# A change to a kernel

A Trainium2 kernel in raw Bass. Each change is traced through the code before it is run; then its result is given, and at the end why.

## The inputs

From the reference program:

~~~python
D_MODEL = 1024
BATCH = 1
SEQ = 256
DEPTH = 2
GRID_W = 64
N_Q_HEADS = 8
N_KV_HEADS = 2
HEAD_DIM = 64
Q_BLOCK = 128
ROPE_THETA = 10000.0
ATTN_WIDTH = N_Q_HEADS * HEAD_DIM
KV_WIDTH = N_KV_HEADS * HEAD_DIM
SGU_GROUPS = 8
SGU_WIDTH = 512
SGU_GROUP_DIM = SGU_WIDTH // SGU_GROUPS
SGU_CHUNK = 128
Q_END = ATTN_WIDTH
K_END = Q_END + KV_WIDTH
V_END = K_END + KV_WIDTH
Z_END = V_END + 2 * SGU_WIDTH
GA_END = Z_END + D_MODEL
IN_COLS = GA_END + D_MODEL
N_EXPERTS = 64
TOP_K = 8
N_GROUPS = 8
TOPK_GROUPS = 4
EXPERT_FF = 256
SHARED_FF = 256
ROUTED_SCALE = 2.5
MOE_BLOCK = 128
ALPHA = (2 * DEPTH) ** 0.25
BETA = (8 * DEPTH) ** -0.25
CTX_LEN = 256
N_MIXERS = 2
N_ATT = (DEPTH + 1) // 2
N_RWKV = DEPTH // 2
ATT_Q_HEADS = D_MODEL // HEAD_DIM
ATT_KV_HEADS = ATT_Q_HEADS // 4
ATT_GROUP = ATT_Q_HEADS // ATT_KV_HEADS
WINDOW = 128
BLOCK = 128
ROPE_BASE = 10000.0
RWKV_HEADS = D_MODEL // HEAD_DIM
DECAY_LORA = 64
ICLR_LORA = 64
GATE_LORA = 128
D_FF = 4 * D_MODEL
def setup_inputs(seed=0):
    out = dict(first_inputs(seed))
    for name, value in second_inputs(seed + 1).items():
        if name != "x":
            out[name + "_2"] = value
    return out
def setup_inputs(seed=0):
    import zlib
    import numpy as np
    out = dict(_drawn_inputs(seed))
    spreads = {}
    factors = {'q_scale': 8.0,
     'k_scale': 8.0,
     'sgu_ln_g': 8.0,
     'sgu_ln_b': 8.0,
     'b_spatial': 8.0,
     'w_branch_a': 2.785,
     'att_q_gain_2': 8.0,
     'att_k_gain_2': 8.0,
     'att_sink_2': 8.0,
     'rwkv_w1_2': 5.009,
     'rwkv_w2_2': 4.826,
     'rwkv_gn_g_2': 2.769,
     'rwkv_gn_b_2': 28.036}
    for name, (base, spread) in spreads.items():
        noise = np.random.default_rng([zlib.crc32(name.encode()), seed]).standard_normal(out[name].shape)
        drawn = base * np.exp(spread * noise) if base else spread * noise
        out[name] = jnp.asarray(drawn.astype(out[name].dtype))
    for name, factor in factors.items():
        out[name] = (out[name] * factor).astype(out[name].dtype)
    return out
~~~

## The kernel

This version passes the check below. Parts that the changes do not touch are left out, as marked.

~~~python
import math
from itertools import chain, groupby
from contextlib import ExitStack
import numpy as np
import concourse.bass as bass
from concourse import mybir
from concourse.alu_op_type import AluOpType as ALU
ACT = mybir.ActivationFunctionType
F32 = mybir.dt.float32
F32R = mybir.dt.float32r
AX = mybir.AxisListType.X
ALPHA = 4.0 ** 0.25
# ... lines 13 to 45 left out
        self.sem, self.at, self.n = sem, at, 0
    def __call__(self, key=None, by=1):
# ... lines 48 to 57 left out
        self.tiles, self.of = tiles, {}
        self.restart()
    def restart(self):
        self.freed, self.turn, self.among = [() for _ in self.tiles], 0, range(8)
    def take(self, key, *freed):
        i = self.among[self.turn % len(self.among)]
        self.turn += 1
        return self.hold(i, key, *freed)
    def hold(self, i, key, *freed):
        old, self.freed[i], self.of[key] = self.freed[i], freed, self.tiles[i]
# ... lines 68 to 70 left out
        self.places, self.tiles, self.landed, self.of, self.at = places, tiles, landed, {}, {}
# ... lines 72 to 74 left out
    def take(self, key, used):
        i = self.turn % self.size
        self.turn = i + 1
        old, self.used[i], self.of[key], self.at[key] = self.used[i], used, self.tiles[i], self.places[i]
        return i, self.tiles[i], old
# ... lines 80 to 91 left out
    def act(self, out, in_, func, key=None, bias=0.0, scale=1.0, accum=None):
        more = {} if accum is None else {"accum_out": accum}
        self.e.wait_ge(*self.done.now())
        self.e.activation(out, in_, func, bias=bias, scale=scale, **more).then_inc(*self.done(key))
    def cp(self, out, in_, key=None):
        self.act(out, in_, ACT.Copy, key)
    def fma(self, out, in_, scale, bias, key=None):
        self.act(out, in_, ACT.Identity, key, bias=bias, scale=scale)
# ... lines 100 to 102 left out
    def tt(self, out, a, b, op, key=None):
        self.e.wait_ge(*self.done.now())
        self.e.tensor_tensor(out, a, b, op).then_inc(*self.done(key))
    def stt(self, out, a, s, b, op0, op1, key=None):
        self.e.wait_ge(*self.done.now())
        self.e.scalar_tensor_tensor(out, a, s, b, op0, op1).then_inc(*self.done(key))
    def ts(self, out, a, s1, s2, op0, op1, key=None):
        more = (s1, None, op0) if op1 is None else (s1, s2, op0, op1)
        self.e.wait_ge(*self.done.now())
        self.e.tensor_scalar(out, a, *more).then_inc(*self.done(key))
    def fma(self, out, in_, scale, bias, key=None):
        self.ts(out, in_, scale, bias, ALU.mult, ALU.add, key)
    def red(self, out, a, op, key=None):
        self.e.wait_ge(*self.done.now())
        self.e.tensor_reduce(out, a, AX, op).then_inc(*self.done(key))
    def rcp(self, out, a, key=None):
        self.e.wait_ge(*self.done.now())
        self.e.reciprocal(out, a).then_inc(*self.done(key))
    def cp(self, out, a, key=None):
        self.e.wait_ge(*self.done.now())
        self.e.tensor_copy(out, a).then_inc(*self.done(key))
    def ms(self, out, value, key=None):
        self.e.wait_ge(*self.done.now())
        self.e.memset(out, value).then_inc(*self.done(key))
    def top8(self, out, a, key=None):
        self.e.wait_ge(*self.done.now())
        self.e.max(out, a).then_inc(*self.done(key))
    def drop8(self, out, vals, a, imm, key=None):
        self.e.wait_ge(*self.done.now())
        self.e.match_replace(out, vals, a, imm).then_inc(*self.done(key))
    def bns(self, out, a, key=None):
        self.e.wait_ge(*self.done.now())
        self.e.bn_stats(out, a).then_inc(*self.done(key))
    def bna(self, out, a, key=None):
        self.e.wait_ge(*self.done.now())
        self.e.bn_aggr(out, a).then_inc(*self.done(key))
    def scan(self, out, a, b, key=None):
        self.e.wait_ge(*self.done.now())
        self.e.tensor_tensor_scan(out, a, b, 0.0, ALU.mult, ALU.add).then_inc(*self.done(key))
def bc(a, dim, n):
    dims = [list(d) for d in a.ap]
    dims.insert(dim, [0, n])
    return bass.AP(a.tensor, a.offset, dims)
def f32(a):
    return a.bitcast(F32)
def group(pe, out, pairs, start=True, stop=True):
    ins = None
    for i, (a, b) in enumerate(pairs):
        ins = pe.matmul(out, a, b, start=start and i == 0, stop=stop and i == len(pairs) - 1)
    return ins
def program(nc, D, out):
    ctx = ExitStack()
    with ctx:
        def sb(name, n):
            return ctx.enter_context(nc.sbuf_tensor(name, [128, n], F32))
        at = Values()
        signals, reached = [], {}
        def signal(name):
            signals.append(Signal(ctx.enter_context(nc.semaphore(name)), at))
# ... lines 162 to 166 left out
        ident = sb("ident", 128)
# ... lines 168 to 182 left out
        psum = Banks([ctx.enter_context(nc.psum_tensor(f"ps{i}", [128, 512], F32)) for i in range(8)])
# ... lines 184 to 187 left out
        made = signal("pe_made")
# ... lines 189 to 196 left out
        tiles = [arena[:, o:o + 2048] for o in place]
# ... lines 198 to 219 left out
        def load(sp, key, used, src, parts=None, also=()):
# ... lines 221 to 227 left out
            sp.dma_start(dst, src).then_inc(*weights.landed[i](key, 16))
        def freed(pe, old):
            for key in old:
                reach(pe, *at[key])
        def reach(pe, sem, n):
            if reached.get(sem, 0) < n:
                pe.wait_ge(sem, n)
                reached[sem] = n
        VECTORS = [(0, v) for v in range(6)] + [(1, v) for v in range(6)]
        FROM = (2, 8, 12)
# ... lines 238 to 518 left out
        def attend_pe(pe, pump, H, between=None):
            name = H.name
            psum.among = range(6)
            for what, h, g in H.order():
# ... lines 523 to 548 left out
                elif what == "values":
                    if h % 8 == 0 and g == 0:
                        for t in range(2):
                            _, old = psum.hold(6 + t, (name, "o", h // 8, t), (name, "o out", h // 8, t))
# ... lines 553 to 561 left out
                    ins.then_inc(*made((name, "values", h, g)))
# ... lines 563 to 575 left out
        def attend_out(eng, do, mine, H, what, h, g):
            name = H.name
            if what == "turn":
                ti, before = H.buffer(h, g)
                if ti == mine:
                    if before:
                        eng.wait_ge(*at[name, "values", *before])
# ... lines 583 to 589 left out
        def attend_dve(dve, pump, H, between=None):
            do, name = VectorSteps(dve, formed), H.name
            for what, h, g in H.order():
# ... lines 593 to 611 left out
                elif what == "group":
# ... lines 613 to 618 left out
                    dve.wait_ge(*at[name, "values", 8 * h + 7, H.spans[8 * h + 7] - 1])
# ... lines 620 to 640 left out
        def ended(eng, name, *others):
            for other in others:
                eng.wait_ge(*at["end", name, other])
# ... lines 644 to 666 left out
        M = MixerMemory()
# ... lines 668 to 673 left out
        def mixer_pool(pool, l):
# ... lines 675 to 679 left out
            for dst, src in ((M.gain, D["qk_gain"][l].partition_broadcast(128)), (M.tabs, D["rope1"]),
# ... lines 681 to 684 left out
                pool.dma_start(dst, src).then_inc(*tables["mixer"](("mixer", l), 16) if dst is M.ws else tables["mixer"](None, 16))
# ... lines 686 to 708 left out
        def mixer_pe(pe, pump, l):
# ... lines 710 to 745 left out
            for a in range(3):
                b, old = psum.take(("qkT", l, a), ("qkT out", l, a))
                freed(pe, old)
                for s in range(2):
                    for t in range(2):
                        if a < 2:
                            src = M.q4[:, t, 4 * a + 2 * s:4 * a + 2 * s + 2, :].rearrange("p h d -> p (h d)")
                        else:
                            src = M.TM[:, t * 256 + s * 128:t * 256 + s * 128 + 128]
# ... lines 755 to 831 left out
        def mixer_dve(dve, pump, l):
# ... lines 833 to 852 left out
            def pairs(v):
                if len(v.shape) == 3:
                    w_ = v.rearrange("p h (j e) -> p h j e", e=2)
                    return w_[:, :, :, 0], w_[:, :, :, 1]
                w_ = v.rearrange("p (j e) -> p j e", e=2)
                return w_[:, :, 0], w_[:, :, 1]
# ... lines 859 to 939 left out
        ACC = 4
# ... lines 941 to 970 left out
        def expert_rows(eng, name, l, e, first=FIRST):
# ... lines 972 to 995 left out
        def moe_pe(pe, l):
# ... lines 997 to 1023 left out
            pe.matmul(b[:, n:2 * n], ones[:, :], E.mk[:, o:o + n], start=False, stop=True).then_inc(*made(("first places", l)))
# ... lines 1025 to 1079 left out
            for p, new, Q, ks in rounds(l):
# ... lines 1081 to 1090 left out
                else:
                    _, old = psum.hold(1, ("st", l, 0), ("st out", l, 0))
# ... lines 1093 to 1109 left out
                if new is not None:
                    out = [("htt", l, new)] + [("st out", l, new + 1)] * (new < NR - 1)
                    _, old = psum.hold(new % 2, ("gu", l, new), *out)
# ... lines 1113 to 1117 left out
                if p < 0:
                    places()
                    for i in range(4):
                        _, old = psum.hold(ACC + i, ("sum", l, i), ("sum out", l, i))
# ... lines 1122 to 1136 left out
                def block():
                    for e in range(64):
                        for t in range(2):
                            _, old = psum.hold((p % 2, 2)[t], ("over gu", l, e, t), ("over h", l, e, t))
# ... lines 1141 to 1168 left out
                if new == SHARE:
                    _, old = psum.hold(p % 2, ("shared up", l), ("shared h", l, 1))
# ... lines 1171 to 1254 left out
        def moe_dve(dve, l):
# ... lines 1256 to 1273 left out
            turns = bass.AP(wrap.tensor, wrap.offset, [list(wrap.ap[0]), [16, 16], [1, 4], [1, 8]])
# ... lines 1275 to 1319 left out
            dve.wait_ge(*at["first places", l])
# ... lines 1321 to 1456 left out
        def eighths_pe(pe, key, streams, m):
            banks = []
# ... lines 1459 to 1585 left out
        def v8(a):
            return a.rearrange("p (k t) -> p k t", k=8)
        OUT_AT = range(20, 28)
        class AttentionMemory:
            def first(self, h):
# ... lines 1591 to 1610 left out
        B = AttentionMemory()
# ... lines 1612 to 1643 left out
        def turning_pe(pe, s, src, warm=0):
# ... lines 1645 to 1657 left out
        def attention_pe(pe, pump):
# ... lines 1659 to 1675 left out
            for a in TURNS:
# ... lines 1677 to 1679 left out
                for t in range(4):
                    if a < 8:
                        src = B.q4[:, t, 2 * a:2 * a + 2, :].rearrange("p h d -> p (h d)")
                    else:
                        src = B.TM[:, t * 512 + (a - 8) * 128:t * 512 + (a - 8) * 128 + 128]
# ... lines 1685 to 1797 left out
        class ScanMemory:
            def __init__(self):
# ... lines 1800 to 1808 left out
                self.xx, self.aT, self.xg = v8(xx), v8(aT), v8(xg)
                self.mixed = v8(mixa), v8(mixb), v8(mixc), v8(mixv)
# ... lines 1811 to 1814 left out
                self.Y = self.sg
                self.kd = v8(kd)
                self.SG = s0, s1
                self.G = [v8(tiles[3]), v8(tiles[4])]
                self.tq, self.var = zip(*[carve(self.base + d * 9240, 2048, 512) for d in range(2)])
                self.tq = [v8(a) for a in self.tq]
# ... lines 1821 to 1823 left out
        R = ScanMemory()
        class ScanBuffers:
            def __init__(self, d):
                (AR, BK, GB, GK, GL0, GL1, Xn, Xt, Y, BN, KN, VN, C, Ep, pc) = carve(
                    R.base + d * 9240, *[1024] * 4, *[512] * 9, 520, 16)
# ... lines 1829 to 1836 stand in the diff
                c0 = d * 512
                self.mG = R.cs[:, c0:c0 + 128].rearrange("p (e t) -> p e t", e=2)
                self.level = [R.cs[:, c0 + 128 + 64 * i:c0 + 192 + 64 * i] for i in range(6)]
                self.I = R.cs[:, 1024:1088]
        SB = [ScanBuffers(d) for d in range(2)]
        def rwkv_pool(pool):
# ... lines 1843 to 1845 left out
            pool.dma_start(tri[:, 0:160], D["heads"]).then_inc(*tables["scan"]("scan", 16))
# ... lines 1847 to 1881 left out
        def features_pe(pe, s):
# ... lines 1883 to 1885 left out
            def lora(name, src, m, n, low, nd):
# ... lines 1887 to 1891 left out
                group(pe, b[0:n, 0:256], [(w[:, k, :], src[:, k, :]) for k in range(8)]).then_inc(*made(("low " + name, s)))
# ... lines 1893 to 1948 left out
        def spread_pe(pe, key, rows, ready, warm=0):
            for j in range(4):
                _, old = psum.take((key, "spread", j), (key, "spread out", j))
# ... lines 1952 to 1960 left out
        def spread_dve(dve, do, key, dst, done=None):
# ... lines 1962 to 1965 left out
        def sums_pe(pe, key, src, ready):
            reach(pe, *at["scan"])
            reach(pe, *at[ready])
            for q in range(4):
                b, old = psum.take((key, q), (key, "out", q))
                freed(pe, old)
                for c in range(2):
                    ins = pe.matmul(b[:, c * 256:c * 256 + 256], R.bo, src[:, 2 * q + c, :], start=True, stop=True)
                ins.then_inc(*made((key, q)))
# ... lines 1975 to 2078 left out
        def chunks(d):
            return range(4) if d == 0 else range(3, -1, -1)
        def in_turn(s, first, second, beside=()):
            beside, late = iter(beside), 2 * s
            for i in range(8):
                next(beside, None)
                if i >= late:
                    next(first)
            for _ in beside:
                pass
            for _ in range(late):
                next(first)
            ways = [first, second]
# ... lines 2092 to 2095 left out
        def steps(s, d):
            order = list(chunks(d))
            for j, c in enumerate(order):
# ... lines 2099 to 2101 left out
                    z = ("z", "start", d) if s == 1 else ("z", 1, d, order[-1])
                yield j, c, z, order[j + 1] if j < 3 else None
        def each_head():
# ... lines 2105 to 2110 stand in the diff
            m, ne = SB[d], 2 if s == 0 else 1
            Z = R.Z[d]
            def bank(key, *freed_by):
                b, old = psum.take(key, *freed_by)
                freed(pe, old)
                return v8(b[:, :])
            def heads(b, lhs, rhs, start=True, stop=True, cross=False):
# ... lines 2118 to 2135 stand in the diff
                return ends
            for j, c, z, _ in steps(s, d):
                def key(*what):
                    return what[0], s, d, c, *what[1:]
                if (s, d, j) == (0, 0, 2):
                    sums_pe(pe, "bonus", R.bonus, "bonus part")
# ... lines 2142 to 2238 stand in the diff
            def bank(key):
                return v8(psum.of[key][:, :])
# ... lines 2241 to 2246 stand in the diff
                    act.wait_ge(*at["k", s, d, chunks(d)[j - 1]])
                if d:
                    act.wait_ge(*at["from the end", s, d, c])
                do.act(m.pc[j % 2], sums[:, :, 63], ACT.Exp, ("pc", s, d, c), scale=-EXPM05)
                if d == 0:
                    if j:
                        act.wait_ge(*at["ar", s, d, chunks(d)[j - 1]])
                    do.act(m.C, sums, ACT.Exp, ("inverse", s, d, c), scale=EXPM05)
                    do.act(m.Ep[:, :, 1:65], sums, ACT.Exp, ("decays", s, d, c), scale=-EXPM05)
                else:
                    do.act(m.C, m.Ep[:, :, 0:64], ACT.Exp, ("inverse", s, d, c), scale=EXPM05)
                    do.act(m.Ep, m.Ep, ACT.Exp, ("decays", s, d, c), scale=-EXPM05)
            for j, c, _, after in steps(s, d):
                def key(*what):
                    return what[0], s, d, c, *what[1:]
                if j == 0:
                    if d:
# ... lines 2264 to 2278 stand in the diff
                            do.act(R.bonus[:, k, :], R.bonus[:, k, :], ACT.Copy, "bonus part" if k == 7 else None,
                                   scale=vec("r_k")[:, k:k + 1])
                    if (s, d, j, lev) == (0, 0, 2, 3):
                        act.wait_ge(*at["bonus", "out", 3])
# ... lines 2283 to 2305 stand in the diff
            def bank(key):
                return v8(psum.of[key][:, :])
            def from_the_end(c):
                sums = R.sg[d][:, :, c * 64:c * 64 + 64]
                do.tt(m.Ep[:, :, 1:65], bc(sums[:, :, 63], 2, 64), sums, ALU.subtract)
                do.cp(m.Ep[:, :, 0], sums[:, :, 63], ("from the end", s, d, c))
# ... lines 2312 to 2318 stand in the diff
                    do.tt(m.AR[:, :, 1, :], R.r[:, :, t], m.until, ALU.mult, ("ar", s, d, c))
            dve.wait_ge(*at["scan"])
            if d == 0:
                do.ms(m.Ep[:, :, 0:1], 1.0)
            for j, c, z, after in steps(s, d):
                def key(*what):
                    return what[0], s, d, c, *what[1:]
                if j == 0:
                    if d == 1:
# ... lines 2328 to 2345 stand in the diff
                if (s, d, j) == (0, 0, 2):
                    dve.wait_ge(*at["wide out", 0, 2, 3])
                    for q in range(4):
                        dve.wait_ge(*at["bonus", q])
                        do.tt(R.bonus[:, 2 * q:2 * q + 2, :], R.vT[:, 2 * q:2 * q + 2, :],
                              psum.of["bonus", q][:, :].rearrange("p (c t) -> p c t", c=2), ALU.mult, ("bonus", "out", q))
                yield
                yield
                for name, dst in (("xn", m.Xn), ("xt", m.Xt)):
# ... lines 2355 to 2361 stand in the diff
                        from_the_end(after)
                    if (s, d, j, lev) == (1, 0, 2, 3):
# ... lines 2364 to 2367 left out
                        shift_dve(do, 0)
                    yield
# ... lines 2370 to 2375 stand in the diff
                do.tt(R.Z[d], R.Z[d], bank(key("dz")), ALU.add, key("dz out"))
                dve.wait_ge(*at[key("pc")])
                do.tt(R.Z[d], R.Z[d], bc(m.pc[j % 2], 2, 64), ALU.mult, key("z"))
                yield
        def scan_pool(pool, s, d):
            do, m = VectorSteps(pool, filled), SB[d]
# ... lines 2382 to 2388 stand in the diff
            for j, c, z, after in steps(s, d):
                def key(*what):
# ... lines 2391 to 2406 stand in the diff
                    yield
# ... lines 2408 to 2415 stand in the diff
            for k in range(8):
                if k % 2 == 0:
# ... lines 2418 to 2423 left out
        def read_act(act, d):
            do = ScalarSteps(act, acted)
            for q in range(4):
                act.wait_ge(*at[("mean", d), "out", q])
                do.act(R.tq[d][:, 2 * q:2 * q + 2, :], R.Y[d][:, 2 * q:2 * q + 2, :], ACT.Square, ("square", d, q))
# ... lines 2429 to 2433 left out
        def read_dve(dve, d):
            do, Yd = VectorSteps(dve, formed), R.Y[d]
            for q in range(4):
                dve.wait_ge(*at[("mean", d), q])
# ... lines 2438 to 2458 left out
        def rwkv_pe(pe):
# ... lines 2460 to 2464 left out
            for i in range(4):
                w = weights.of["rw_o", i].rearrange("p (k c) -> p k c", k=8)
                reach(pe, *at["rw_o", i])
                for c in range(2):
# ... lines 2469 to 2476 left out
                    ins.then_inc(*made(("read out", 2 * i + c)))
# ... lines 2478 to 2486 left out
        def rwkv_dve(dve):
# ... lines 2488 to 2497 left out
            for mt in range(8):
                dve.wait_ge(*at["read out", mt])
# ... lines 2500 to 2584 left out
        def pool(gp):
            gp.memset(ident[:, :], 0.0).then_inc(*filled("zeros"))
            gp.wait_ge(*at["zeros"])
            gp.affine_select(out=ident[:, :], in_=ident[:, :], compare_op=ALU.not_equal, fill=1.0, base=0,
                             pattern=[[-1, 128]], channel_multiplier=1).then_inc(*filled("ident"))
# ... lines 2590 to 2605 left out
        for engine in (sync, tensor, scalar, vector, pool):
            engine(rehearsal)
        at.counting = False
# ... lines 2609 to 2630 left out
def layout(I):
    I = {k: np.asarray(v) for k, v in I.items()}
# ... lines 2633 to 2701 left out
    row, col = (t // 64 - 2).astype(np.float32), (t % 64 - 32).astype(np.float32)
# ... lines 2703 to 2705 left out
    C = np.repeat(c, 2, 1)
# ... lines 2707 to 2710 left out
def layout2(I):
    A = {}
    first = cols_i(I["ada_w_2"][0])[0:20]
# ... lines 2714 to 2735 left out
    C = np.concatenate([np.cos(ar), np.cos(ar), np.cos(ac), np.cos(ac)], 1)
# ... lines 2737 to 2742 left out
    one = p[:, None] // 64 == np.arange(32)[None, :] % 2
    two = p[:, None] % 32 == p[None, :] // 64
# ... lines 2745 to 2749 left out
        same = i[:, None] // (2 * m_) == i[None, :] // (2 * m_)
# ... lines 2751 to 2755 left out
    parts.append(np.tile(np.eye(64, dtype=np.float32), (2, 1)))
# ... lines 2757 to 2772 left out
~~~

## The check

Each version is built for the chip and then run in the instruction-level simulator with its race detector on. The run must end, and the outputs must be finite and agree with the reference within bounds. A version can fail by a data race, a semaphore race, a deadlock, NaN or inf, wrong values, a read of memory that it has not written, or a refusal by the build. The simulator fills memory that was never written with NaN and refuses most reads of bytes that still belong to an earlier tile. The race detector takes semaphore waits and drains, with what follows from them, as order. Queue order serves between TensorE's matmuls and transposes, except in the row-tile case below; on another engine it does not order a compute instruction's write after an earlier compute instruction's read, whatever the distance. It also counts as data races, when nothing orders them, two engines on one PSUM bank and 32-partition quadrant, reads included; two matmuls from different row tiles of one tiling mode into one bank and quadrant; and two Pool instructions in which different Q7 cores both read or both write the same 16 partitions, the cores being counted from each operand's start partition. A wait on an engine's compute instruction covers its earlier compute instructions. Most reads of SBUF or PSUM bytes last written under another tensor's name are refused, padding included.

## Change 1, to the kernel above

~~~diff
--- before.py
+++ after.py
@@ -1829,8 +1829,9 @@
                 self.AR, self.BK, self.GB, self.GK = (
                     a.rearrange("p (a e t) -> p a e t", a=8, e=2) for a in (AR, BK, GB, GK))
                 self.GL = [v8(GL0), v8(GL1)]
-                self.Xn, self.Xt, self.Y, self.BN, self.KN, self.VN, self.C = (v8(a) for a in (Xn, Xt, Y, BN, KN, VN, C))
-                self.T, self.U = self.GL[0], self.Y
+                self.Xn, self.Xt, self.Y, self.C = (v8(a) for a in (Xn, Xt, Y, C))
+                self.BKN, self.VU = [v8(BN), v8(KN)], [v8(VN), self.C]
+                self.T, self.U1 = self.GL[0], self.Xn
                 self.Ep = v8(Ep)
                 self.after, self.until = (self.Ep[:, :, d:d + 64], self.Ep[:, :, 1 - d:65 - d])
                 self.pc = [pc[:, i * 8:i * 8 + 8] for i in range(2)]
@@ -2105,6 +2106,8 @@
             for a in range(8):
                 for o in (0, 64):
                     yield a, slice(o, o + 64)
+        def seat(a, o):
+            return slice(a // 4 * 64, a // 4 * 64 + 64), o.start // 16 + a % 4
         def other(o):
             return slice(64, 128) if o.start == 0 else slice(0, 64)
         def scan_pe(pe, s, d):
@@ -2118,18 +2121,53 @@
                 for a, o in each_head():
                     yield pe.matmul(b[other(o) if cross else o, a, :], lhs[o, a, :], rhs[o, a, :], start=start and a == 0,
                                     stop=stop and a == 7)
-            def turned(b, src, cross=False):
+            def turned(b, src):
                 for a, o in each_head():
-                    yield pe.matmul(b[other(o) if cross else o, a, :], src[o, a, :], ident[o, o], start=True, stop=True)
+                    yield pe.matmul(b[o, a, :], src[o, a, :], ident[o, o], start=True, stop=True)
             def moved(b, src):
+                for o in (slice(0, 64), slice(64, 128)):
+                    ins = pe.matmul(b[other(o), :, :].rearrange("p a t -> p (a t)"), ident[o, o],
+                                    src[o, :, :].rearrange("p a t -> p (a t)"), start=True, stop=True)
+                return ins
+            def turned_pair(b, a, src, away):
+                k, i = seat(a, slice(0, 64))
+                return pe.matmul(b[other(k) if away else k, i::4, :], src, ident[:, :], start=True, stop=True)
+            def pairs(banks):
                 for a, o in each_head():
-                    yield pe.matmul(b[other(o), a, :], ident[o, o], src[o, a, :], start=True, stop=True)
-            def pairs(b, q, e, cross):
-                for a in range(8 // ne * q, 8 // ne * (q + 1)):
-                    for o in (slice(0, 64), slice(64, 128)):
-                        f = (a - 8 // ne * q) * 64 * ne
-                        yield pe.matmul(b[other(o) if cross else o, f:f + 64 * ne], m.BK[o, a, e, :],
-                                        m.AR[o, a, 0:ne, :].rearrange("p e t -> p (e t)"), start=True, stop=True)
+                    k, i = seat(a, o)
+                    for e in range(2):
+                        ins = pe.matmul(banks[o.start // 64][e][k if e else other(k), i % 4, :, :], m.BK[o, a, e, :],
+                                        m.AR[o, a, 0:ne, :], start=True, stop=True)
+                    if a == 7:
+                        ins.then_inc(*made(("pairs", s, d, c, o.start // 64)))
+            def by_values(t):
+                for i, k in each_head():
+                    yield pe.matmul(t[i // 4][k, i % 4, :], m.GK[k, i, 0, :], m.VU[k.start // 64][k, i, :], start=i % 4 == 0,
+                                    stop=False)
+            def by_state(t):
+                for a, o in each_head():
+                    k, i = seat(a, o)
+                    yield pe.matmul(t[i // 4][k, i % 4, :], m.AR[o, a, 0, :], Z[o, a, :], start=False, stop=i % 4 == 3)
+            def read(y, G, away):
+                for a, o in each_head():
+                    k, i = seat(a, o)
+                    r = other(k) if away else k
+                    yield pe.matmul(y[a // 4][o, a % 4, :], m.VU[a // 4][r, i, :], G[r, i, 1, :],
+                                    start=not away and a % 4 == 0, stop=away and a % 4 == 3)
+            def read_state(y):
+                for a, o in each_head():
+                    yield pe.matmul(y[a // 4][o, a % 4, :], Z[o, a, :], m.AR[o, a, 1, :], start=False, stop=False)
+            def two_banks(name):
+                banks = []
+                for h in range(2):
+                    b, old = psum.take(("%s" % name, s, d, c, h), (name + " out", s, d, c, h))
+                    freed(pe, old)
+                    banks.append(b[:, 0:256].rearrange("p (a t) -> p a t", a=4))
+                return banks
+            def to_state(dz):
+                for a, o in each_head():
+                    _, i = seat(a, o)
+                    yield pe.matmul(dz[o, a, :], m.BKN[a // 4][:, i, :], m.VU[a // 4][:, i, :], start=True, stop=True)
             def alternate(*ways):
                 for ends in zip(*ways):
                     pass
@@ -2142,97 +2180,109 @@
                 reach(pe, *at[key("ar")])
                 reach(pe, *at[key("b")])
                 reach(pe, *at[key("k")])
-                for q in range(ne):
-                    gb, old = psum.take(key("gb", q), key("gb out", q))
-                    freed(pe, old)
-                    gk, old = psum.take(key("gk", q), key("gk out", q))
-                    freed(pe, old)
-                    gb, gk = alternate(pairs(gb, q, 0, True), pairs(gk, q, 1, False))
-                    gb.then_inc(*made(key("gb", q)))
-                    gk.then_inc(*made(key("gk", q)))
-                yield
-                bn = bank(key("bn"), key("bn out"))
-                kn = bank(key("kn"), key("kn out"))
-                bn, kn = alternate(turned(bn, m.BK[:, :, 0, :], True), turned(kn, m.BK[:, :, 1, :]))
-                bn.then_inc(*made(key("bn")))
-                kn.then_inc(*made(key("kn")))
+                banks = []
+                for h in range(2):
+                    if s == 0:
+                        halves_ = []
+                        for name in ("gb", "gk"):
+                            b, old = psum.take(key(name, h), key(name + " out", h))
+                            freed(pe, old)
+                            halves_.append(b[:, :].rearrange("p (a e t) -> p a e t", a=4, e=2))
+                    else:
+                        b, old = psum.take(key("gb", h), key("gb out", h), key("gk out", h))
+                        freed(pe, old)
+                        halves_ = [b[:, x:x + 256].rearrange("p (a e t) -> p a e t", a=4, e=1) for x in (0, 256)]
+                    banks.append(halves_)
+                pairs(banks)
+                yield
+                turns = [bank(key("bkn", h), key("bkn out", h)) for h in range(2)]
+                for h in range(2):
+                    for a in range(4 * h, 4 * h + 4):
+                        turned_pair(turns[h], a, m.BK[:, a, 0, :], True)
+                        ins = turned_pair(turns[h], a, m.BK[:, a, 1, :], False)
+                    ins.then_inc(*made(key("bkn", h)))
                 yield
                 xn = bank(key("xn", 0), key("xn out", 0))
                 xt = bank(key("xt", 0), key("xt out", 0))
                 reach(pe, *at[key("first")])
-                xn, xt = alternate(turned(xn, m.GL[0]), moved(xt, m.GL[0]))
+                xn, = alternate(turned(xn, m.GL[0]))
                 xn.then_inc(*made(key("xn", 0)))
-                xt.then_inc(*made(key("xt", 0)))
+                moved(xt, m.GL[0]).then_inc(*made(key("xt", 0)))
                 if (s, d, j) == (1, 0, 2):
                     norm_pe(pe, ("scan", 0), 0, R.sq[0])
                 yield
-                for lev in range(1, 6):
+                for lev in range(1, 5):
                     b = bank(key("ax", lev), key("ax out", lev))
                     reach(pe, *at[key("level", lev)])
                     reach(pe, *at[key("xn out", lev - 1)])
-                    if lev == (5 if d == j == 0 else 1):
+                    ax, = alternate(heads(b, m.GL[lev % 2], m.Xn, cross=True))
+                    ax.then_inc(*made(key("ax", lev)))
+                    if lev == 4:
                         vn = bank(key("vn"), key("vn out"))
-                        if lev == 5:
+                        if d == j == 0:
                             reach(pe, *at["wide out", s, 2, 3])
-                        ax, vn = alternate(heads(b, m.GL[lev % 2], m.Xn, cross=True),
-                                           turned(vn, R.vT[:, :, c * 64:c * 64 + 64]))
-                        ax.then_inc(*made(key("ax", lev)))
-                        vn.then_inc(*made(key("vn")))
-                    elif lev == 5:
-                        t = bank(key("t"), key("t out"))
-                        reach(pe, *at[key("vn out")])
-                        reach(pe, *at[key("gk out", ne - 1)])
-                        ax, _ = alternate(heads(b, m.GL[lev % 2], m.Xn, cross=True), heads(t, m.GK[:, :, 0, :], m.VN, stop=False))
-                    else:
-                        ax, = alternate(heads(b, m.GL[lev % 2], m.Xn, cross=True))
-                    if lev != (5 if d == j == 0 else 1):
-                        ax.then_inc(*made(key("ax", lev)))
+                        for a in range(8):
+                            ins = turned_pair(vn, a, R.vT[:, a, c * 64:c * 64 + 64], False)
+                        ins.then_inc(*made(key("vn")))
                     yield
                     reach(pe, *at[key("ax out", lev)])
                     reach(pe, *at[key("xt out", lev - 1)])
-                    if lev < 5:
+                    if lev < 4:
                         bn = bank(key("xn", lev), key("xn out", lev))
                         bt = bank(key("xt", lev), key("xt out", lev))
                         xn, xt = alternate(heads(bn, m.Xt, m.Y, cross=True), heads(bt, m.Y, m.Xt))
                         xn.then_inc(*made(key("xn", lev)))
+                        xt.then_inc(*made(key("xt", lev)))
                     else:
                         b = bank(key("xt", lev), key("xt out", lev))
                         xt, = alternate(heads(b, m.Y, m.Xt))
-                    xt.then_inc(*made(key("xt", lev)))
-                    if d == j == 0 and lev == 5:
-                        t = bank(key("t"), key("t out"))
+                        xt.then_inc(*made(key("xt", lev)))
+                        t = two_banks("t")
                         reach(pe, *at[key("vn out")])
-                        reach(pe, *at[key("gk out", ne - 1)])
-                        alternate(heads(t, m.GK[:, :, 0, :], m.VN, stop=False))
+                        reach(pe, *at[key("gk out", 1)])
+                        values, = alternate(by_values(t))
+                        values.then_inc(*made(key("t values")))
                     yield
                 reach(pe, *at[z])
-                last, = alternate(heads(t, m.AR[:, :, 0, :], Z, start=False))
+                reach(pe, *at[key("t values")])
+                last, = alternate(by_state(t))
                 last.then_inc(*made(key("t")))
+                yield
+                b = bank(key("u1"), key("u1 out"))
+                reach(pe, *at[key("t out", 1)])
+                reach(pe, *at[key("xt out", 4)])
+                last, = alternate(heads(b, m.Xt, m.T, cross=True))
+                last.then_inc(*made(key("u1")))
+                yield
+                b = bank(key("w"), key("w out"))
+                reach(pe, *at[key("u1 out")])
+                reach(pe, *at[key("level", 5)])
+                last, = alternate(heads(b, m.GL[1], m.U1, cross=True))
+                last.then_inc(*made(key("w")))
+                yield
                 if s == 0:
-                    y = bank(key("y"), key("y out"))
-                    alternate(heads(y, m.VN, m.GK[:, :, 1, :], stop=False))
-                yield
-                b = bank(key("u"), key("u out"))
+                    y = two_banks("y")
+                    last, = alternate(read(y, m.GK, False))
+                    last.then_inc(*made(key("y values")))
+                b = bank(key("u"), key("u out", 0), key("u out", 1))
+                reach(pe, *at[key("w out")])
+                last, = alternate(heads(b, m.Xt, m.T, cross=True))
+                last.then_inc(*made(key("u")))
+                if s == 0:
+                    reach(pe, *at[key("y values")])
+                    last, = alternate(read_state(y))
+                    last.then_inc(*made(key("y state")))
+                yield
                 dz = bank(key("dz"), key("dz out"))
-                reach(pe, *at[key("t out")])
-                reach(pe, *at[key("xt out", 5)])
-                u, straight = alternate(heads(b, m.Xt, m.T, cross=True), heads(dz, m.KN, m.VN, stop=False))
-                u.then_inc(*made(key("u")))
-                straight.then_inc(*made(key("dz straight")))
-                yield
-                reach(pe, *at[key("u out")])
-                reach(pe, *at[key("dz straight")])
+                for h in range(2):
+                    reach(pe, *at[key("u out", h)])
+                    reach(pe, *at[key("bkn out", h)])
+                last, = alternate(to_state(dz))
+                last.then_inc(*made(key("dz")))
                 if s == 0:
-                    straight, last = alternate(heads(y, Z, m.AR[:, :, 1, :], start=False, stop=False),
-                                               heads(dz, m.BN, m.U, start=False, cross=True))
-                    straight.then_inc(*made(key("y straight")))
-                    last.then_inc(*made(key("dz")))
-                    reach(pe, *at[key("y straight")])
-                    last, = alternate(heads(y, m.U, m.GB[:, :, 1, :], start=False, cross=True))
+                    reach(pe, *at[key("y state")])
+                    last, = alternate(read(y, m.GB, True))
                     last.then_inc(*made(key("y")))
-                else:
-                    last, = alternate(heads(dz, m.BN, m.U, start=False, cross=True))
-                    last.then_inc(*made(key("dz")))
                 yield
         def scan_act(act, s, d):
             do, m = ScalarSteps(act, acted), SB[d]
@@ -2241,6 +2291,8 @@
             def out(dst, key):
                 act.wait_ge(*at[key])
                 do.cp(dst, bank(key), (key[0] + " out", *key[1:]))
+            def half_of(key):
+                return psum.of[key][:, 0:256].rearrange("p (a t) -> p a t", a=4)
             def decays(j, c):
                 sums = R.sg[d][:, :, c * 64:c * 64 + 64]
                 if j:
@@ -2264,15 +2316,15 @@
                         act.wait_ge(*at["wide", s, 2, 3])
                     decays(0, c)
                 yield
-                out(m.BN, key("bn"))
-                out(m.KN, key("kn"))
+                for h in range(2):
+                    out(m.BKN[h], key("bkn", h))
                 yield
                 if (s, d, j) == (1, 0, 1):
                     do.act(R.sq[0], X[0], ACT.Square, (("scan", 0), "squared", 0))
                 if (s, d, j) == (1, 0, 3):
                     norm_scale(act, do, ("scan", 0), 1, 0, 0, R.sq[0], R.AB, R.dst_of)
                 yield
-                for lev in range(1, 6):
+                for lev in range(1, 5):
                     if (s, d, j, lev) == (0, 0, 1, 3):
                         act.wait_ge(*at["rk"])
                         for k in range(8):
@@ -2283,23 +2335,35 @@
                         for k in range(8):
                             do.act(R.bonus[:, k, :], R.bonus[:, k, :], ACT.Identity, "bonus done" if k == 7 else None,
                                    bias=vec("gn_b")[:, k:k + 1])
-                    if lev == (5 if d == j == 0 else 1):
-                        out(m.VN, key("vn"))
+                    if lev == 4:
+                        act.wait_ge(*at[key("vn")])
+                        if after is not None:
+                            act.wait_ge(*at["k", s, d, after])
+                        for h, o in enumerate((slice(0, 64), slice(64, 128))):
+                            do.cp(m.VU[h][o], bank(key("vn"))[o], key("vn out") if h else None)
                     if (s, d, j, lev) == (1, 0, 2, 1):
                         norm_root(act, do, ("scan", 0), 0, R.Rs[0])
                     if lev == 2 and after is not None:
                         decays(j + 1, after)
                     yield
-                    if lev < 5:
+                    if lev < 4:
                         out(m.Xn, key("xn", lev))
                     out(m.Xt, key("xt", lev))
                     yield
-                out(m.T, key("t"))
-                yield
-                out(m.U, key("u"))
+                act.wait_ge(*at[key("t")])
+                for h in range(2):
+                    do.cp(m.T[:, 4 * h:4 * h + 4, :], half_of(key("t", h)), key("t out", h))
+                yield
+                out(m.U1, key("u1"))
+                yield
+                yield
+                act.wait_ge(*at[key("u")])
+                do.cp(m.VU[1][0:64], bank(key("u"))[0:64], key("u out", 1))
                 yield
                 if s == 0:
-                    out(R.Y[d][:, :, c * 64:c * 64 + 64], key("y"))
+                    act.wait_ge(*at[key("y")])
+                    for h in range(2):
+                        do.cp(R.Y[d][:, 4 * h:4 * h + 4, c * 64:c * 64 + 64], half_of(key("y", h)), key("y out", h))
                 yield
         def scan_dve(dve, s, d):
             do, m, ne = VectorSteps(dve, formed), SB[d], 2 if s == 0 else 1
@@ -2312,7 +2376,7 @@
             def scaled(j, c):
                 t = slice(c * 64, c * 64 + 64)
                 if j:
-                    dve.wait_ge(*at["y straight" if s == 0 else "t", s, d, chunks(d)[j - 1]])
+                    dve.wait_ge(*at["y state" if s == 0 else "t", s, d, chunks(d)[j - 1]])
                 dve.wait_ge(*at["decays", s, d, c])
                 do.stt(m.AR[:, :, 0, :], R.kk[:, :, t], -1.0, m.after, ALU.mult, ALU.mult, ("ar", s, d, c) if s else None)
                 if s == 0:
@@ -2328,18 +2392,19 @@
                         dve.wait_ge(*at["wide", s, 2, 3])
                         from_the_end(c)
                     scaled(0, c)
-                n = 8 // ne
-                for q in range(ne):
-                    dve.wait_ge(*at[key("gb", q)])
-                    do.tt(m.GL[0][:, n * q:n * q + n, :],
-                          psum.of[key("gb", q)][:, :].rearrange("p (a e t) -> p a e t", a=n, e=ne)[:, :, 0, :],
-                          bc(m.level[0], 1, n), ALU.mult, key("first") if q == ne - 1 else None)
+                def pair(name, h):
+                    if s == 0:
+                        return psum.of[key(name, h)][:, :].rearrange("p (a e t) -> p a e t", a=4, e=2)
+                    x = 256 if name == "gk" else 0
+                    return psum.of[key("gb", h)][:, x:x + 256].rearrange("p (a e t) -> p a e t", a=4, e=1)
+                for h in range(2):
+                    dve.wait_ge(*at["pairs", s, d, c, h])
+                    do.tt(m.GL[0][:, 4 * h:4 * h + 4, :], pair("gb", h)[:, :, 0, :], bc(m.level[0], 1, 4), ALU.mult,
+                          key("first") if h else None)
                 for name, dst in (("gb", m.GB), ("gk", m.GK)):
-                    for q in range(ne):
-                        dve.wait_ge(*at[key(name, q)])
-                        do.tt(dst[:, n * q:n * q + n, 0:ne, :],
-                              psum.of[key(name, q)][:, :].rearrange("p (a e t) -> p a e t", a=n, e=ne),
-                              bc(m.mG[:, 0:ne, :], 1, n), ALU.mult, key(name + " out", q))
+                    for h in range(2):
+                        do.tt(dst[:, 4 * h:4 * h + 4, 0:ne, :], pair(name, h), bc(m.mG[:, 0:ne, :], 1, 4), ALU.mult,
+                              key(name + " out", h))
                 if (s, d, j) == (0, 0, 1):
                     dve.wait_ge(*at["gate low", 1])
                     do.tt(R.bonus, R.r, R.k, ALU.mult, "rk")
@@ -2355,7 +2420,7 @@
                     dve.wait_ge(*at[key(name, 0)])
                     do.tt(dst, bank(key(name, 0)), bc(m.I, 1, 8), ALU.add, key(name + " out", 0))
                 yield
-                for lev in range(1, 6):
+                for lev in range(1, 5):
                     dve.wait_ge(*at[key("ax", lev)])
                     do.tt(m.Y, bank(key("ax", lev)), bc(m.I, 1, 8), ALU.add, key("ax out", lev))
                     if lev == 1 and d == 1 and after is not None:
@@ -2370,6 +2435,13 @@
                     yield
                 yield
                 yield
+                dve.wait_ge(*at[key("w")])
+                dve.wait_ge(*at[key("t out", 1)])
+                do.tt(m.T, m.T, bank(key("w")), ALU.add, key("w out"))
+                yield
+                dve.wait_ge(*at[key("u")])
+                do.cp(m.VU[0][64:128], bank(key("u"))[64:128], key("u out", 0))
+                yield
                 if after is not None:
                     scaled(j + 1, after)
                 dve.wait_ge(*at[key("dz")])
@@ -2382,7 +2454,7 @@
             def grown(j, c):
                 t = slice(c * 64, c * 64 + 64)
                 if j:
-                    pool.wait_ge(*at["kn", s, d, chunks(d)[j - 1]])
+                    pool.wait_ge(*at["bkn", s, d, chunks(d)[j - 1], 1])
                 pool.wait_ge(*at["inverse", s, d, c])
                 do.tt(m.BK[:, :, 0, :], R.b[:, :, t], m.C, ALU.mult, ("b", s, d, c))
                 do.tt(m.BK[:, :, 1, :], R.k[:, :, t], m.C, ALU.mult, ("k", s, d, c))
@@ -2391,16 +2463,14 @@
                     return what[0], s, d, c, *what[1:]
                 if j == 0:
                     grown(0, c)
-                pool.wait_ge(*at[key("gb out", 1 if s == 0 else 0)])
+                pool.wait_ge(*at[key("gb out", 1)])
                 do.tt(m.GL[1], m.GB[:, :, 0, :], bc(m.level[1], 1, 8), ALU.mult, key("level", 1))
                 yield
                 yield
                 yield
-                for lev in range(1, 6):
-                    if lev < 5:
-                        pool.wait_ge(*at[key("ax", lev - 1) if lev > 1 else key("xt", 0)])
-                        do.tt(m.GL[(lev + 1) % 2], m.GB[:, :, 0, :], bc(m.level[lev + 1], 1, 8), ALU.mult,
-                              key("level", lev + 1))
+                for lev in range(1, 5):
+                    pool.wait_ge(*at[key("ax", lev - 1) if lev > 1 else key("xt", 0)])
+                    do.tt(m.GL[(lev + 1) % 2], m.GB[:, :, 0, :], bc(m.level[lev + 1], 1, 8), ALU.mult, key("level", lev + 1))
                     if lev == 3 and after is not None:
                         grown(j + 1, after)
                     yield
@@ -2408,8 +2478,10 @@
                 yield
                 yield
                 yield
+                yield
+                yield
         def read_pe(pe, d):
-            sums_pe(pe, ("mean", d), R.Y[d], ("y out", 0, d, chunks(d)[-1]))
+            sums_pe(pe, ("mean", d), R.Y[d], ("y out", 0, d, chunks(d)[-1], 1))
             yield
             b, old = psum.take(("var sums", d), ("var root", d))
             freed(pe, old)
~~~

### Trace

1. The hunks, in order.
- Buffers: `BKN = [BN, KN]`, `VU = [VN, C]` (so `VU[1]` aliases `C`), `U1 = Xn`.
- `seat(a, o)` gives partition half `k = a // 4` and column `i = o.start // 16 + a % 4`.
- New or rewritten PE helpers: `turned`, `moved` with 512 columns, `turned_pair`, `pairs`, `by_values`, `by_state`, `read`, `read_state`, `two_banks`, `to_state`.
- PE body: levels 1 to 4, then stages `t`, `u1`, `w`, `u`, `dz`; `t` and `y` take two banks each.
- ScalarE: `half_of`, then copies of `bkn`, `vn`, `t`, `u1`, half of `u`, and `y`.
- VectorE: waits on `y state` and `pairs`; `T += w`; copies the other half of `u`.
- Pool: waits on `bkn 1` and `gb out 1`; four levels; two more yields.
- `read_pe` waits on `y out …, 1`.

2. Do the yields agree? PE has 3 + 8 + 5 = 16 per chunk, and so has ScalarE. VectorE has 3 + 8, two bare yields, `w`, `u` and the final one. Pool has 3 + 8 + 5. The old count was 3 + 10 + 3 = 16. Part of the loop bodies is left out; two yields per level follows from that count.

3. Can the ring of eight banks wrap onto a bank still held? `in_turn` advances `first` eight steps before `ways = [first, second]`; the alternation lines are left out. The `t` banks are taken in step 11 with `xt` and released in step 12. Between them the other direction is in step 3 or 4 and takes at most two banks, apart from `norm_pe` at `(1, 0, 2)`, whose takes are left out. `y0`, `y1`, `u` are taken in step 15, the other direction (step 7 or 8) takes at most two, then `dz`: six of eight. Step 1 at `(0, 0, 2)` takes four bonus and four pair banks, all released by VectorE in its step 1.

4. Is there a wait cycle? ScalarE in step 10 waits on `("k", s, d, after)`. Pool makes it at level 3 from `inverse` (ScalarE, level 2) and `bkn 1` (PE, step 2), both earlier. `vn` waits on `wide out` in step 10, after `beside` has been drained.

5. Layout. Head (a=5, o=64) has k = 64:128, i = 5. `pairs` writes bank 1, column 1, B at `other(k)` and K at `k`; VectorE copies bank h to columns `4h:4h+4`, giving column 5. `GL` and `Xn` sit at `other(k)`, `moved` puts `Xt` at `k`, and the crossed `ax` puts `Y` at `k`. `turned_pair` writes columns `1::4` = 1 and 5, for o = 0 and o = 64. `VU[h]` has V in half h. `u` crosses to `other(k)`: `VU[1][0:64]` and `VU[0][64:128]`. `to_state` contracts 128 rows, K·V plus B·U, matching `BKN[h]`.

6. The dropped level. The old result was `u = Xt5ᵀT = XtᵀYT` with `Y = I + GLᵀXn`. Each level sets `Xn = XtᵀY` and `Xt = YᵀXt`, so `Xn = Xtᵀ`. Then `u1 = XtᵀT = XnT`, `w = GL[1]ᵀu1` and `u = Xtᵀ(T + w)`, which is the same expression. Pool's level 4 writes level 5 into `GL[1]`, and PE reaches `key("level", 5)`.

7. Do two row tiles write one bank and quadrant unordered?
- `pairs` picks the bank by `o.start // 64`, so each bank sees one row tile.
- `by_values` writes half k from rows k. `by_state` writes bank `i // 4` from rows o only, behind `reach(… "t values")`.
- `read(…, False)` uses rows k per bank, `read_state` follows `y values`, and `read(…, True)` follows `y state`.
- `moved` sends each row tile to different quadrants.

8. Written-bits. The Trainium skill, "PSUM — Partial Sum Buffer", states that a first matmul clears the bits of its bank on the quadrants it writes, and that later ones overwrite where the bit is clear. `by_values` starts at i = 0 and 4, once per half. Columns 1 to 3 overwrite, and `by_state` adds. In `y`, `a % 4 == 0` starts once per `o` and bank. `bkn`, `vn` and `dz` never accumulate. Both halves of every region read are written: columns 0:256 of `t` and `y`, all eight columns of `bkn` and `vn`.

9. Two engines on the `u` bank. ScalarE reads `[0:64]` and VectorE `[64:128]`, which are quadrants 0–1 and 2–3. The same page says different quadrants of one bank run clean. The bank is released by both `u out` keys.

10. The alias `VU[1] = C`.
- ScalarE writes `C` for the next chunk at level 2, Pool reads it at level 3, and ScalarE overwrites it at level 4 behind `act.wait_ge(*at["k", s, d, after])`.
- At j = 3 the last Pool read is this chunk's `k`, which PE reached before making `vn`.
- The level-2 write follows ScalarE's wait on this chunk's `bkn`, issued after the previous `to_state` and `read`. The check lets that wait cover them.
- `decays(0, c)` in the second pass: d = 1 waits on `wide`. For d = 0, ScalarE has waited on direction 1's trailing PE steps, which come after direction 0's last `dz`.

11. Other overwrites.
- `U1` over `Xn` waits on `u1`, later than `ax 4`.
- `T` over `GL[0]` waits on `t`, also later than `ax 4`. VectorE's `T += w` waits on `w` and `t out 1`.
- `AR` waits on `y state` (s = 0) or `t` (s = 1), its last readers.
- `BK` waits on `bkn 1`, which follows `pairs`.
- `Z` waits on `dz`, issued after `read_state`.
- `GB`, `GK` and `GL[0]` of the next chunk wait on `pairs`; PE had reached Pool's level 5 before that.
- `VU[0][64:128]` waits on `u`, later than the previous chunk's readers.
- `to_state` reaches both `u out` and both `bkn out` keys; `vn out` was reached in step 11.

12. Legality. `moved` is fp32 with 512 columns, exactly one bank. `turned_pair` has K = 128, M = 64 and an output starting at partition 0 or 64, of shape [64, 2, 64] against 128 moving columns. The stride lies in a free dimension; whether the builder accepts this output form is not decided by the printed lines. VectorE's add has one PSUM input. No SBUF is added. Any use of the renamed keys `y out`, `u out` or `kn` in left-out lines cannot be checked.

13. Weighing. No printed line gives a fault: the step counts agree, the banks do not wrap, the algebra is preserved and each change of row tile within a bank and quadrant has its wait. The riskiest new access is ScalarE's write of V into `VU[1]`, which is `C`, closed by `act.wait_ge(*at["k", s, d, after])`. The remaining risk is a refusal of the strided matmul output or an ordering that rests on omitted lines. The forecast is a pass.

Verdict before the run: it passes the check (chance of passing: 80 in 100).

### Result

The version passed the check. It also gave the right result on a Trainium2 chip.

## Why change 1 passed

A near version failed with a data race:

~~~text
PsumBankConflict: PSUM bank conflict (core 0): PE WRITE(ps0) and the earlier PE WRITE(ps0) both use PSUM bank 0, partitions 64-95, and nothing orders them: the earlier instruction is PE instruction #8187 and engine PE is only synchronized with PE instructions through #8178. PSUM collision: two Tensor Engine matmuls from different row tiles (stationary operands at SBUF partitions 0 and 64, tiling mode 64x64) write the same PSUM bank quadrant (partitions 64-127 and 64-127) without ordering. The PE array runs different row tiles of one tiling mode concurrently; on trn2 this is NRT error 1004 (PSUM_COLLISION) at 4 or more fp32 columns per matmul and silently wrong sums at 1-2 columns.
[cut]
~~~

From that version to this one (the hunks that bear on the fault; 9 others are left out):

~~~diff
--- before.py
+++ after.py
@@ -2108,5 +2108,5 @@
                     yield a, slice(o, o + 64)
         def seat(a, o):
-            return slice(a // 4 * 64, a // 4 * 64 + 64), 2 * (a % 4) + o.start // 64
+            return slice(a // 4 * 64, a // 4 * 64 + 64), o.start // 16 + a % 4
         def other(o):
             return slice(64, 128) if o.start == 0 else slice(0, 64)
@@ -2132,27 +2132,37 @@
             def turned_pair(b, a, src, away):
                 k, i = seat(a, slice(0, 64))
-                return pe.matmul(b[other(k) if away else k, i:i + 2, :].rearrange("p i t -> p (i t)"), src, ident[:, :],
-                                 start=True, stop=True)
-            def pairs(b, q, e, away):
-                n = 8 // ne
+                return pe.matmul(b[other(k) if away else k, i::4, :], src, ident[:, :], start=True, stop=True)
+            def pairs(banks):
                 for a, o in each_head():
                     k, i = seat(a, o)
-                    if i // n == q:
-                        f = (i - n * q) * 64 * ne
-                        yield pe.matmul(b[other(k) if away else k, f:f + 64 * ne], m.BK[o, a, e, :],
-                                        m.AR[o, a, 0:ne, :].rearrange("p e t -> p (e t)"), start=True, stop=True)
+                    for e in range(2):
+                        ins = pe.matmul(banks[o.start // 64][e][k if e else other(k), i % 4, :, :], m.BK[o, a, e, :],
+                                        m.AR[o, a, 0:ne, :], start=True, stop=True)
+                    if a == 7:
+                        ins.then_inc(*made(("pairs", s, d, c, o.start // 64)))
             def by_values(t):
                 for i, k in each_head():
-                    yield pe.matmul(t[k, i, :], m.GK[k, i, 0, :], m.VU[k.start // 64][k, i, :], start=i == 0, stop=False)
+                    yield pe.matmul(t[i // 4][k, i % 4, :], m.GK[k, i, 0, :], m.VU[k.start // 64][k, i, :], start=i % 4 == 0,
+                                    stop=False)
             def by_state(t):
                 for a, o in each_head():
                     k, i = seat(a, o)
-                    yield pe.matmul(t[k, i, :], m.AR[o, a, 0, :], Z[o, a, :], start=False, stop=i == 7)
+                    yield pe.matmul(t[i // 4][k, i % 4, :], m.AR[o, a, 0, :], Z[o, a, :], start=False, stop=i % 4 == 3)
             def read(y, G, away):
                 for a, o in each_head():
                     k, i = seat(a, o)
                     r = other(k) if away else k
-                    yield pe.matmul(y[o, a, :], m.VU[a // 4][r, i, :], G[r, i, 1, :], start=not away and a == 0,
-                                    stop=away and a == 7)
+                    yield pe.matmul(y[a // 4][o, a % 4, :], m.VU[a // 4][r, i, :], G[r, i, 1, :],
+                                    start=not away and a % 4 == 0, stop=away and a % 4 == 3)
+            def read_state(y):
+                for a, o in each_head():
+                    yield pe.matmul(y[a // 4][o, a % 4, :], Z[o, a, :], m.AR[o, a, 1, :], start=False, stop=False)
+            def two_banks(name):
+                banks = []
+                for h in range(2):
+                    b, old = psum.take(("%s" % name, s, d, c, h), (name + " out", s, d, c, h))
+                    freed(pe, old)
+                    banks.append(b[:, 0:256].rearrange("p (a t) -> p a t", a=4))
+                return banks
             def to_state(dz):
                 for a, o in each_head():
@@ -2171,12 +2181,18 @@
                 reach(pe, *at[key("b")])
                 reach(pe, *at[key("k")])
-                for q in range(ne):
-                    gb, old = psum.take(key("gb", q), key("gb out", q))
-                    freed(pe, old)
-                    gk, old = psum.take(key("gk", q), key("gk out", q))
-                    freed(pe, old)
-                    gb, gk = alternate(pairs(gb, q, 0, True), pairs(gk, q, 1, False))
-                    gb.then_inc(*made(key("gb", q)))
-                    gk.then_inc(*made(key("gk", q)))
+                banks = []
+                for h in range(2):
+                    if s == 0:
+                        halves_ = []
+                        for name in ("gb", "gk"):
+                            b, old = psum.take(key(name, h), key(name + " out", h))
+                            freed(pe, old)
+                            halves_.append(b[:, :].rearrange("p (a e t) -> p a e t", a=4, e=2))
+                    else:
+                        b, old = psum.take(key("gb", h), key("gb out", h), key("gk out", h))
+                        freed(pe, old)
+                        halves_ = [b[:, x:x + 256].rearrange("p (a e t) -> p a e t", a=4, e=1) for x in (0, 256)]
+                    banks.append(halves_)
+                pairs(banks)
                 yield
                 turns = [bank(key("bkn", h), key("bkn out", h)) for h in range(2)]
@@ -2222,7 +2238,7 @@
                         xt, = alternate(heads(b, m.Y, m.Xt))
                         xt.then_inc(*made(key("xt", lev)))
-                        t = bank(key("t"), key("t out"))
+                        t = two_banks("t")
                         reach(pe, *at[key("vn out")])
-                        reach(pe, *at[key("gk out", ne - 1)])
+                        reach(pe, *at[key("gk out", 1)])
                         values, = alternate(by_values(t))
                         values.then_inc(*made(key("t values")))
@@ -2246,5 +2262,5 @@
                 yield
                 if s == 0:
-                    y = bank(key("y"), key("y out"))
+                    y = two_banks("y")
                     last, = alternate(read(y, m.GK, False))
                     last.then_inc(*made(key("y values")))
~~~

The weak place is `seat`: the output half becomes `k = a // 4`, while the stationary operand stays at rows `o`. The rule, from the message and the Trainium skill, "PSUM — Partial Sum Buffer": matmuls from different row tiles of one tiling mode must not write one bank and quadrant without order. The earlier kernel wrote `b[other(o) if cross else o, …]`, so within one call each row tile had its own half; where `dz` and `y` changed from straight to crossed, it waited on `dz straight` and `y straight`.

In the near version `i = 2 * (a % 4) + o.start // 64` gives heads (0, 0) and (0, 64) columns 0 and 1. `i // n == q` puts them in one `gb` bank, both at `other(k)` = 64:128, with no wait. That matches "stationary operands at SBUF partitions 0 and 64" writing partitions 64-127. It is likely this pair; the message does not name it.

Here `banks[o.start // 64]` gives each row tile its own banks. `o.start // 16 + a % 4` makes `i // 4` equal to `o.start // 64`, so `t[i // 4]` in `by_state` sees one row tile, and `y[a // 4]` does the same in `read`. The single-bank `by_state` and `read` of the near version have the same defect (not run that far). Where rows change within a bank and quadrant, `t values`, `y values` and `y state` are reached first.

The trace in hindsight. The forecast was right. Step 7 decided it: `pairs` picks its bank by `o.start // 64`, and each later change of row tile within a bank and quadrant has its wait. Step 13 ranked the `VU[1] = C` alias as riskiest; the near run points to the row tiles instead. Left-out lines carried step 3 (alternation, `norm_pe` takes) and the last bullet of step 10 (order of `decays(0, c)` after the previous pass). The result settles these, and both doubts of step 12: the build accepts the `i::4` output, and no stale key is looked up. The chip run, not the simulator pass, shows right values on hardware.

To carry over. When a change makes a matmul's output partitions independent of its stationary operand's rows, list for each PSUM bank and quadrant which row tiles write it. Each needs either a single row tile or, between row tiles of one tiling mode, a semaphore wait or an explicit drain at every change of tile.
